# Removal of the early-stop build switch from all five engine programs of the backbone kernel

A Trainium2 kernel in raw Bass, reviewed for correctness before it was run.

## The reference

~~~python
import jax, jax.numpy as jnp
from jax import lax
import numpy as np
D_MODEL = 1024
BATCH = 1
SEQ = 256
DEPTH = 2
CTX_LEN = 256
GRID_W = 64
NORM_EPS = 1e-6
NEG_INF = -1e30
POOL_WINDOWS = (2, 4, 8, 16)
POOL_GROUPS = len(POOL_WINDOWS)
POOL_GROUP_DIM = D_MODEL // 16
POOL_DIM = POOL_GROUPS * POOL_GROUP_DIM
HEAD_DIM = 64
ATTN_HEADS = D_MODEL // 128
ATTN_KV_HEADS = ATTN_HEADS // 4
Q_PER_KV = ATTN_HEADS // ATTN_KV_HEADS
ATTN_DIM = ATTN_HEADS * HEAD_DIM
KV_DIM = ATTN_KV_HEADS * HEAD_DIM
ATTN_WINDOW = 128
ATTN_BLOCK = 128
ROPE_BASE = 10000.0
ROPE_AXIS_DIM = HEAD_DIM // 2
HG_HEADS = 4
HG_DIM = 64
HG_WIDTH = HG_HEADS * HG_DIM
HG_CHUNK = 64
MIX_WIDTH = POOL_DIM + ATTN_DIM + HG_WIDTH
IN_SIZES = (POOL_DIM, ATTN_DIM, KV_DIM, KV_DIM, HG_WIDTH, HG_WIDTH, HG_WIDTH, HG_WIDTH, HG_WIDTH)
IN_SPLITS = tuple(sum(IN_SIZES[:i + 1]) for i in range(len(IN_SIZES) - 1))
IN_COLS = sum(IN_SIZES)
N_GROUPS = 4
EXPERTS_PER_GROUP = 8
N_EXPERTS = N_GROUPS * EXPERTS_PER_GROUP
TOP_K = 2
EXPERT_HIDDEN = D_MODEL // 2
MOE_BLOCK = 256
kernel_name = 'hybrid_pool_swa_hgrn2_hmoe_dit'
def rms_norm(t, g):
    tf = t.astype(jnp.float32)
    y = tf * lax.rsqrt(jnp.mean(tf * tf, axis=-1, keepdims=True) + NORM_EPS)
    return (y * g.astype(jnp.float32)).astype(t.dtype)
def modulate(t, g, shift, scale):
    return rms_norm(t, g) * (1.0 + scale) + shift
def to_heads(t, n):
    return t.reshape(t.shape[0], t.shape[1], n, t.shape[-1] // n)
def axial_rope(n_rows):
    row = jnp.repeat(jnp.arange(n_rows, dtype=jnp.float32), GRID_W)
    col = jnp.tile(jnp.arange(GRID_W, dtype=jnp.float32), n_rows)
    inv = ROPE_BASE ** (-jnp.arange(0, ROPE_AXIS_DIM, 2, dtype=jnp.float32) / ROPE_AXIS_DIM)
    ang = jnp.concatenate([row[:, None] * inv, col[:, None] * inv], axis=-1)
    return jnp.cos(ang), jnp.sin(ang)
def apply_rope(t, cos, sin):
    tf = t.astype(jnp.float32)
    half = HEAD_DIM // 2
    t1, t2 = tf[..., :half], tf[..., half:]
    c, s = cos[:, None, :], sin[:, None, :]
    return jnp.concatenate([t1 * c - t2 * s, t2 * c + t1 * s], axis=-1).astype(t.dtype)
def pool_mixer(u, pool_w, pool_scale):
    B_, L, _ = u.shape
    uf = u.astype(jnp.float32)
    cs = jnp.concatenate([jnp.zeros((B_, 1, POOL_DIM), jnp.float32), jnp.cumsum(uf, axis=1)], axis=1)
    t = jnp.arange(L)
    means = []
    for gi, w in enumerate(POOL_WINDOWS):
        lo = jnp.clip(t - (w - 1) // 2, 0, L)
        hi = jnp.clip(t + w // 2 + 1, 0, L)
        csg = cs[..., gi * POOL_GROUP_DIM:(gi + 1) * POOL_GROUP_DIM]
        means.append((csg[:, hi] - csg[:, lo]) / (hi - lo).astype(jnp.float32)[None, :, None])
    pooled = jnp.concatenate(means, axis=-1) - uf
    y = jnp.einsum('blgc,gcd->blgd', pooled.reshape(B_, L, POOL_GROUPS, POOL_GROUP_DIM),
                   pool_w.astype(jnp.float32))
    return y.reshape(B_, L, POOL_DIM) * pool_scale.astype(jnp.float32)
def windowed_sink_attention(q, k, v, kc, vc, sink):
    B_, L = q.shape[:2]
    nb = L // ATTN_BLOCK
    scale = HEAD_DIM ** -0.5
    qb = q.reshape(B_, nb, ATTN_BLOCK, ATTN_KV_HEADS, Q_PER_KV, HEAD_DIM)
    def band_blocks(t):
        tp = jnp.pad(t, ((0, 0), (ATTN_BLOCK, ATTN_BLOCK), (0, 0), (0, 0)))
        tp = tp.reshape(B_, nb + 2, ATTN_BLOCK, ATTN_KV_HEADS, HEAD_DIM)
        return jnp.concatenate([tp[:, :-2], tp[:, 1:-1], tp[:, 2:]], axis=2)
    kb, vb = band_blocks(k), band_blocks(v)
    q_pos = jnp.arange(L).reshape(nb, ATTN_BLOCK)
    k_pos = jnp.arange(nb)[:, None] * ATTN_BLOCK - ATTN_BLOCK + jnp.arange(3 * ATTN_BLOCK)[None, :]
    band = ((jnp.abs(q_pos[:, :, None] - k_pos[:, None, :]) <= ATTN_WINDOW)
            & (k_pos[:, None, :] >= 0) & (k_pos[:, None, :] < L))
    s_loc = jnp.einsum('bnqkgd,bnskd->bkgnqs', qb, kb).astype(jnp.float32) * scale
    s_loc = jnp.where(band, s_loc, NEG_INF)
    s_ctx = jnp.einsum('bnqkgd,bckd->bkgnqc', qb, kc).astype(jnp.float32) * scale
    sink_l = jnp.broadcast_to(sink.astype(jnp.float32).reshape(1, ATTN_KV_HEADS, Q_PER_KV, 1, 1, 1),
                              s_loc.shape[:-1] + (1,))
    p = jax.nn.softmax(jnp.concatenate([s_loc, s_ctx, sink_l], axis=-1), axis=-1)
    n_loc = 3 * ATTN_BLOCK
    n_ctx = kc.shape[1]
    p_loc = p[..., :n_loc].astype(v.dtype)
    p_ctx = p[..., n_loc:n_loc + n_ctx].astype(v.dtype)
    o = (jnp.einsum('bkgnqs,bnskd->bnqkgd', p_loc, vb)
         + jnp.einsum('bkgnqc,bckd->bnqkgd', p_ctx, vc))
    return o.reshape(B_, L, ATTN_DIM)
def context_attention(qc, kc, vc, sink):
    B_, C = qc.shape[:2]
    qb = qc.reshape(B_, C, ATTN_KV_HEADS, Q_PER_KV, HEAD_DIM)
    s = jnp.einsum('bqkgd,bckd->bkgqc', qb, kc).astype(jnp.float32) * (HEAD_DIM ** -0.5)
    sink_c = jnp.broadcast_to(sink.astype(jnp.float32).reshape(1, ATTN_KV_HEADS, Q_PER_KV, 1, 1),
                              s.shape[:-1] + (1,))
    p = jax.nn.softmax(jnp.concatenate([s, sink_c], axis=-1), axis=-1)[..., :C]
    o = jnp.einsum('bkgqc,bckd->bqkgd', p.astype(vc.dtype), vc)
    return o.reshape(B_, C, ATTN_DIM)
def gla_chunk_scan(q, k, v, log_f, s0):
    B_, L, H, _ = q.shape
    dv = v.shape[-1]
    nc = L // HG_CHUNK
    def chunks(t):
        return t.astype(jnp.float32).reshape(B_, nc, HG_CHUNK, H, t.shape[-1]).transpose(1, 0, 3, 2, 4)
    tri = jnp.tril(jnp.ones((HG_CHUNK, HG_CHUNK), bool))[:, :, None]
    def step(S, inp):
        qi, ki, vi, gi = inp
        b = jnp.cumsum(gi, axis=2)
        diff = b[:, :, :, None, :] - b[:, :, None, :, :]
        decay = jnp.exp(jnp.where(tri, diff, NEG_INF))
        scores = jnp.einsum('bhtd,bhsd,bhtsd->bhts', qi, ki, decay)
        o = (jnp.einsum('bhts,bhsv->bhtv', scores, vi)
             + jnp.einsum('bhtd,bhdv->bhtv', qi * jnp.exp(b), S))
        b_end = b[:, :, -1:, :]
        S_new = (jnp.exp(b_end[:, :, 0, :])[..., None] * S
                 + jnp.einsum('bhsd,bhsv->bhdv', ki * jnp.exp(b_end - b), vi))
        return S_new, o
    s_fin, oc = lax.scan(step, s0.astype(jnp.float32), (chunks(q), chunks(k), chunks(v), chunks(log_f)))
    return oc.transpose(1, 0, 3, 2, 4).reshape(B_, L, H, dv), s_fin
def hgrn_forget(z, lb):
    f = lb + (1.0 - lb) * jax.nn.sigmoid(z)
    return jnp.log(f), (1.0 - lb) * jax.nn.sigmoid(-z)
def hgrn_prepare(parts, lb_f, lb_b):
    hq, hi, hzf, hzb, hgate = parts
    heads = lambda t: to_heads(t.astype(jnp.float32), HG_HEADS)
    q = jax.nn.silu(heads(hq))
    v = heads(hi)
    gf, kf = hgrn_forget(heads(hzf), lb_f.reshape(HG_HEADS, HG_DIM))
    gb, kb = hgrn_forget(heads(hzb), lb_b.reshape(HG_HEADS, HG_DIM))
    return q, v, gf, kf, gb, kb, heads(hgate)
def hgrn_readout(o, gate, norm_g):
    B_, L = o.shape[:2]
    return (rms_norm(o, norm_g) * jax.nn.silu(gate)).reshape(B_, L, HG_WIDTH)
def hgrn_mixer(lat_parts, ctx_parts, lb_f, lb_b, norm_g, ctx_out):
    q, v, gf, kf, gb, kb, gate = hgrn_prepare(lat_parts, lb_f, lb_b)
    qc, vc, gfc, kfc, gbc, kbc, gatec = hgrn_prepare(ctx_parts, lb_f, lb_b)
    rev = lambda t: jnp.flip(t, axis=1)
    s0 = jnp.zeros((q.shape[0], HG_HEADS, HG_DIM, HG_DIM), jnp.float32)
    oc_f, sc_f = gla_chunk_scan(qc, kfc, vc, gfc, s0)
    oc_b, sc_b = gla_chunk_scan(rev(qc), rev(kbc), rev(vc), rev(gbc), s0)
    o_f, _ = gla_chunk_scan(q, kf, v, gf, sc_f)
    o_b, _ = gla_chunk_scan(rev(q), rev(kb), rev(v), rev(gb), sc_b)
    out = hgrn_readout(o_f + rev(o_b), gate, norm_g)
    out_c = hgrn_readout(oc_f + rev(oc_b), gatec, norm_g) if ctx_out else None
    return out, out_c
def token_mixers(p, pc, pool_w, pool_scale, q_norm_g, k_norm_g, sink, lb_f, lb_b, hg_norm_g,
                 cos, sin, ctx_out):
    u, q, k, v, hq, hi, hzf, hzb, hgate = jnp.split(p, IN_SPLITS, axis=-1)
    uc, qc, kc, vc, hqc, hic, hzfc, hzbc, hgatec = jnp.split(pc, IN_SPLITS, axis=-1)
    dt = p.dtype
    a = pool_mixer(u, pool_w, pool_scale)
    q = apply_rope(rms_norm(to_heads(q, ATTN_HEADS), q_norm_g), cos, sin)
    k = apply_rope(rms_norm(to_heads(k, ATTN_KV_HEADS), k_norm_g), cos, sin)
    v = to_heads(v, ATTN_KV_HEADS)
    kc = rms_norm(to_heads(kc, ATTN_KV_HEADS), k_norm_g)
    vc = to_heads(vc, ATTN_KV_HEADS)
    b = windowed_sink_attention(q, k, v, kc, vc, sink)
    c_lat, c_ctx = hgrn_mixer((hq, hi, hzf, hzb, hgate), (hqc, hic, hzfc, hzbc, hgatec),
                              lb_f, lb_b, hg_norm_g, ctx_out)
    mix = jnp.concatenate([a.astype(dt), b.astype(dt), c_lat.astype(dt)], axis=-1)
    if not ctx_out:
        return mix, None
    ac = pool_mixer(uc, pool_w, pool_scale)
    bc = context_attention(rms_norm(to_heads(qc, ATTN_HEADS), q_norm_g), kc, vc, sink)
    mixc = jnp.concatenate([ac.astype(dt), bc.astype(dt), c_ctx.astype(dt)], axis=-1)
    return mix, mixc
def expert_ffn(h, expert_idx, gate_w, w_gate, w_up, w_down):
    T, D = h.shape
    A = T * TOP_K
    flat_e = expert_idx.reshape(-1)
    order = jnp.argsort(flat_e)
    sorted_e = flat_e[order]
    counts = jnp.bincount(flat_e, length=N_EXPERTS)
    padded = ((counts + MOE_BLOCK - 1) // MOE_BLOCK) * MOE_BLOCK
    padded_end = jnp.cumsum(padded)
    padded_start = padded_end - padded
    start = jnp.cumsum(counts) - counts
    dest = padded_start[sorted_e] + (jnp.arange(A) - start[sorted_e])
    n_blocks = -(-A // MOE_BLOCK) + N_EXPERTS
    P = n_blocks * MOE_BLOCK
    token_sorted = (order // TOP_K).astype(jnp.int32)
    token_of_slot = jnp.zeros((P,), jnp.int32).at[dest].set(token_sorted)
    block_expert = jnp.minimum(
        jnp.searchsorted(padded_end, jnp.arange(n_blocks) * MOE_BLOCK, side='right'), N_EXPERTS - 1)
    xs = h[token_of_slot].reshape(n_blocks, MOE_BLOCK, D)
    def run(args):
        xb, e = args
        hid = jax.nn.silu(xb @ w_gate[e]) * (xb @ w_up[e])
        return hid @ w_down[e]
    ys = lax.map(run, (xs, block_expert)).reshape(P, D)
    contrib = ys[dest].astype(jnp.float32) * gate_w.reshape(-1)[order][:, None]
    return jax.ops.segment_sum(contrib, token_sorted, num_segments=T).astype(h.dtype)
def hier_moe(h, wg, bg, we, be, w_gate, w_up, w_down):
    T = h.shape[0]
    lg = (h @ wg + bg).astype(jnp.float32)
    pg = jax.nn.softmax(lg, axis=-1)
    _, g_idx = lax.top_k(lg, 1)
    p_grp = jnp.take_along_axis(pg, g_idx, axis=-1)
    le = (h @ we + be).astype(jnp.float32).reshape(T, N_GROUPS, EXPERTS_PER_GROUP)
    le = jnp.take_along_axis(le, g_idx[:, :, None], axis=1)[:, 0]
    pe = jax.nn.softmax(le, axis=-1)
    w_top, e_top = lax.top_k(pe, TOP_K)
    w_top = w_top / jnp.sum(w_top, axis=-1, keepdims=True)
    expert_idx = g_idx * EXPERTS_PER_GROUP + e_top
    return expert_ffn(h, expert_idx, p_grp * w_top, w_gate, w_up, w_down)
def setup_inputs(seed: int = 0) -> dict:
    key = jax.random.key(seed)
    ks = jax.random.split(key, 24)
    f32 = jnp.float32
    d = D_MODEL
    def nrm(k, shape, s):
        return jax.random.normal(k, shape, f32) * s
    return {
        'x': nrm(ks[0], (BATCH, SEQ, d), 1.0),
        'c': nrm(ks[1], (BATCH, d), 1.0),
        'ctx': nrm(ks[2], (BATCH, CTX_LEN, d), 1.0),
        'c_ctx': nrm(ks[3], (d,), 1.0),
        'norm1_g': 1.0 + nrm(ks[4], (DEPTH, d), 0.05),
        'norm2_g': 1.0 + nrm(ks[5], (DEPTH, d), 0.05),
        'ada_w': nrm(ks[6], (DEPTH, d, 6 * d), 0.5 * d ** -0.5),
        'ada_b': nrm(ks[7], (DEPTH, 6 * d), 0.02),
        'w_in': nrm(ks[8], (DEPTH, d, IN_COLS), d ** -0.5),
        'w_out': nrm(ks[9], (DEPTH, MIX_WIDTH, d), MIX_WIDTH ** -0.5),
        'pool_w': nrm(ks[10], (DEPTH, POOL_GROUPS, POOL_GROUP_DIM, POOL_GROUP_DIM), POOL_GROUP_DIM ** -0.5),
        'pool_scale': 1.0 + nrm(ks[11], (DEPTH, POOL_DIM), 0.1),
        'q_norm_g': 1.0 + nrm(ks[12], (DEPTH, HEAD_DIM), 0.05),
        'k_norm_g': 1.0 + nrm(ks[13], (DEPTH, HEAD_DIM), 0.05),
        'attn_sink': nrm(ks[14], (DEPTH, ATTN_HEADS), 0.5),
        'hgrn_lb': nrm(ks[15], (DEPTH, 2, HG_WIDTH), 0.5),
        'hgrn_norm_g': 1.0 + nrm(ks[16], (DEPTH, HG_DIM), 0.05),
        'router_group_w': nrm(ks[17], (DEPTH, d, N_GROUPS), d ** -0.5),
        'router_group_b': nrm(ks[18], (DEPTH, N_GROUPS), 0.01),
        'router_expert_w': nrm(ks[19], (DEPTH, d, N_EXPERTS), d ** -0.5),
        'router_expert_b': nrm(ks[20], (DEPTH, N_EXPERTS), 0.01),
        'expert_w_gate': nrm(ks[21], (DEPTH, N_EXPERTS, d, EXPERT_HIDDEN), d ** -0.5),
        'expert_w_up': nrm(ks[22], (DEPTH, N_EXPERTS, d, EXPERT_HIDDEN), d ** -0.5),
        'expert_w_down': nrm(ks[23], (DEPTH, N_EXPERTS, EXPERT_HIDDEN, d), EXPERT_HIDDEN ** -0.5),
    }
def reference(x, c, ctx, c_ctx, norm1_g, norm2_g, ada_w, ada_b, w_in, w_out, pool_w, pool_scale,
              q_norm_g, k_norm_g, attn_sink, hgrn_lb, hgrn_norm_g, router_group_w, router_group_b,
              router_expert_w, router_expert_b, expert_w_gate, expert_w_up, expert_w_down):
    B_, L, _ = x.shape
    C = ctx.shape[1]
    n_rows = L // GRID_W
    cos, sin = axial_rope(n_rows)
    sm = jax.nn.softmax(hgrn_lb.astype(jnp.float32), axis=0)
    lb_all = jnp.cumsum(sm, axis=0) - sm[0]
    s_lat = jax.nn.silu(c)
    s_ctx = jax.nn.silu(c_ctx)
    for l in range(DEPTH):
        ctx_out = l < DEPTH - 1
        mod = (s_lat @ ada_w[l] + ada_b[l])[:, None, :]
        modc = s_ctx @ ada_w[l] + ada_b[l]
        sh1, sc1, g1, sh2, sc2, g2 = jnp.split(mod, 6, axis=-1)
        csh1, csc1, cg1, csh2, csc2, cg2 = jnp.split(modc, 6, axis=-1)
        h = modulate(x, norm1_g[l], sh1, sc1)
        hc = modulate(ctx, norm1_g[l], csh1, csc1)
        mix, mixc = token_mixers(h @ w_in[l], hc @ w_in[l], pool_w[l], pool_scale[l], q_norm_g[l],
                                 k_norm_g[l], attn_sink[l], lb_all[l, 0], lb_all[l, 1], hgrn_norm_g[l],
                                 cos, sin, ctx_out)
        x = x + g1 * (mix @ w_out[l])
        h2 = modulate(x, norm2_g[l], sh2, sc2).reshape(B_ * L, D_MODEL)
        moe_args = (router_group_w[l], router_group_b[l], router_expert_w[l], router_expert_b[l],
                    expert_w_gate[l], expert_w_up[l], expert_w_down[l])
        if ctx_out:
            ctx = ctx + cg1 * (mixc @ w_out[l])
            h2c = modulate(ctx, norm2_g[l], csh2, csc2).reshape(B_ * C, D_MODEL)
            y = hier_moe(jnp.concatenate([h2, h2c], axis=0), *moe_args)
            x = x + g2 * y[:B_ * L].reshape(B_, L, D_MODEL)
            ctx = ctx + cg2 * y[B_ * L:].reshape(B_, C, D_MODEL)
        else:
            y = hier_moe(h2, *moe_args)
            x = x + g2 * y.reshape(B_, L, D_MODEL)
    return x
_drawn_inputs = setup_inputs
def setup_inputs(seed=0):
    import zlib
    import numpy as np
    out = dict(_drawn_inputs(seed))
    spreads = {}
    factors = {'norm1_g': 3.452,
     'q_norm_g': 8.0,
     'k_norm_g': 8.0,
     'attn_sink': 8.0,
     'hgrn_lb': 6.455,
     'hgrn_norm_g': 5.697,
     'router_group_b': 23.582,
     'router_expert_b': 23.249}
    for name, (base, spread) in spreads.items():
        noise = np.random.default_rng([zlib.crc32(name.encode()), seed]).standard_normal(out[name].shape)
        drawn = base * np.exp(spread * noise) if base else spread * noise
        out[name] = __import__('jax').numpy.asarray(drawn.astype(out[name].dtype))
    for name, factor in factors.items():
        out[name] = (out[name] * factor).astype(out[name].dtype)
    return out
~~~

## The kernel before

This version passed the check below.

Parts that the change does not touch are left out, as marked.

~~~python
from contextlib import ExitStack
import numpy as np
import concourse.bass as bass
from concourse import mybir
F32 = mybir.dt.float32
BF16 = mybir.dt.bfloat16
I8 = mybir.dt.int8
I32 = mybir.dt.int32
U32 = mybir.dt.uint32
ALU = mybir.AluOpType
ACT = mybir.ActivationFunctionType
AX = mybir.AxisListType.X
P = 128
DEPTH = 2
D = 1024
KT = D // P
CTX = 256
SEQ = 256
T = CTX + SEQ
NT = T // P
EPS = 1e-6
IN_COLS = 2304
HEADS, HD = 8, 64
LEVELS = 7
CAP = 64
E = 32
GROUPS, EPG = 4, 8
HID = 512
SLOT = 12288
FMIN = float(2.0 ** -63)
BIG = 4096.0
NEG = -3.0e38
RH, TOK, CH, BB, KK, EL = 0, 4096, 8192, 13312, 15360, 17408
ARENA = 21504
RT, RTAB = EL, EL + 1536
NB = E + 15
NBT = 2 * NB
SC, PT, OSB = 8192, 10240, 11264
QTO, KTO, PO = 20480, 22528, 23552
WOUT = SLOT
C_ID, C_BLK, C_ONE, C_IOTA, C_TOK, C_HALF, C_COS, C_SIN = 0, 128, 256, 384, 448, 452, 453, 581
NCF = 709
B_ID, B_ONE, B_TRI, B_BAND = 0, 128, 256, 384
NCB = 896
WIN = [("u", 0, 256, [(0, 256)]),
# ... lines 46 to 50 left out
WIN_AT = {name: (i, off, w) for i, (name, off, w, _) in enumerate(WIN)}
# ... lines 52 to 65 left out
def backbone(nc, x_in, c_in, ctx_in, cctx_in, norm1_g, norm2_g, ada_w, ada_b, w_in, w_out, pool_w,
             pool_scale, q_norm_g, k_norm_g, attn_sink, hgrn_lb, hgrn_norm_g, rg_w, rg_b, re_w, re_b,
             ew_gate, ew_up, ew_down, const_f, const_b, const_mask, const_cnt, out):
    with ExitStack() as ctx:
        def sb(name, shape, dt=F32):
            return ctx.enter_context(nc.sbuf_tensor(name, shape, dt))
        def sem(name):
            return ctx.enter_context(nc.semaphore(name))
# ... lines 74 to 116 left out
        ps = ctx.enter_context(nc.psum_tensor("ps", [P, 8, 512], F32))
        rows_d = nc.dram_tensor("rows_d", (P, P), F32, kind="Internal").ap()
        h2_d = [nc.dram_tensor(f"h2_d{l}", (2 * (T if l == 0 else SEQ), 512), F32, kind="Internal").ap()
                for l in range(DEPTH)]
        y_d = [nc.dram_tensor(f"y_d{l}", (4 * (T if l == 0 else SEQ), 512), F32, kind="Internal").ap()
# ... lines 122 to 144 left out
        PADL = 272
# ... lines 146 to 244 left out
        s_ix = layered("s_ix", 1)
        s_ovi = layered("s_ovi", 1)
        s_gi = layered("s_gi", 32)
        s_si = layered("s_si", 32)
        s_gt = layered("s_gt", 32)
        s_gtc = layered("s_gtc", 32)
        s_gu = layered("s_gu", 32)
        s_sil = layered("s_sil", 32)
        s_hid = layered("s_hid", 32)
        s_ht = layered("s_ht", 32)
        s_htc = layered("s_htc", 32)
        s_dn = layered("s_dn", 32)
        s_y = layered("s_y", 32)
        s_x2 = layered("s_x2", 4)
        s_wgu = [layered(f"s_wgu{q}", 512) for q in range(2)]
        s_wdn = [layered(f"s_wdn{q}", 256) for q in range(2)]
        s_xg = [layered(f"s_xg{q}", 256) for q in range(2)]
        s_scat = [layered(f"s_scat{q}", 256) for q in range(2)]
        s_ov, s_ovw, s_ovx, s_ovs = (sems(n) for n in ("s_ov", "s_ovw", "s_ovx", "s_ovs"))
        s_yl = [sem(f"s_yl{q}") for q in range(2)]
        block = ctx.enter_context(nc.Block())
        QTL = [[0, 1, 2, 3], [2, 3]]
        T0 = [0, CTX]
        TK = [T, SEQ]
        NOV = [2 * n // CAP - 1 for n in TK]
        JMAX = [n // CAP - 1 for n in TK]
# ... lines 271 to 277 left out
        def units(l, step):
            every = [(t, h) for t in QTL[l] for h in range(HEADS)]
            n = len(every) // 8
            return [(step * n + i, t, h) for i, (t, h) in enumerate(every[step * n:(step + 1) * n])]
        def seln(l):
            return selb[:, 0:len(QTL[l])]
        def count(l, n, eng):
            return sum(g[2] == eng for g in in_groups(l)[:n])
        @block.sync
        def _(sp):
            def one(w, l, e):
                return w[l, e] if type(e) is int else w[l, bass.ds(e, 1)].rearrange("o a b -> (o a) b")
            def load_gu(l, e, q, s):
                for j, w in enumerate((ew_gate, ew_up)):
                    sp.dma_start(wt[:, q * SLOT + j * 4096:q * SLOT + (j + 1) * 4096].rearrange("p (k n) -> p k n", k=KT),
                                 one(w, l, e).rearrange("(k p) n -> p k n", p=P)).then_inc(s, 16)
            def load_dn(l, e, q, s):
                sp.dma_start(wt[:, q * SLOT + 8192:(q + 1) * SLOT].rearrange("p (k n) -> p k n", k=4),
                             one(ew_down, l, e).rearrange("(k p) n -> p k n", p=P)).then_inc(s, 16)
# ... lines 297 to 308 left out
            for l in range(DEPTH):
                for i, (name, off, w, srcs) in enumerate(WIN):
                    a = 0
                    for (c0, cw) in srcs:
# ... lines 313 to 315 left out
                        a += cw
                sp.wait_ge(s_ip.h, s_ip.at(l, len(in_groups(l))))
                sp.dma_start(wt[:, WOUT:WOUT + KT * D].rearrange("p (k n) -> p k n", k=KT),
                             w_out[l].rearrange("(k p) n -> p k n", p=P)).then_inc(s_wout, 16)
                load_gu(l, 0, 0, s_wgu[0].h)
                sp.wait_ge(s_hm.h, s_hm.at(l, 2))
                if l == 0:
                    sp.wait_ge(s_rd, 16)
                for v in range(4):
                    for s in range(2):
                        if l == 0 or s == 1:
                            r0 = (l * 4 + v) * 16 + s * 8
                            sp.dma_start(row[v][s], rows_d[r0:r0 + 8, :].rearrange("a b -> (a b)").partition_broadcast(P)
                                         ).then_inc(s_row.h, 16)
                sp.wait_ge(s_otc.h, s_otc.at(l, len(QTL[l])))
                load_dn(l, 0, 0, s_wdn[0].h)
                if not STOP:
                    sp.wait_ge(s_op.h, s_op.at(l, 2 * len(QTL[l])))
                    load_gu(l, 1, 1, s_wgu[1].h)
                    load_dn(l, 1, 1, s_wdn[1].h)
                    with sp.Fori(1, E // 2) as i:
                        for q in range(2):
                            sp.wait_ge(s_gu.h, s_gu.at(l, 2 * i + q - 1))
                            load_gu(l, 2 * i + q, q, s_wgu[q].h)
                            sp.wait_ge(s_dn.h, s_dn.at(l, 2 * i + q - 1))
                            load_dn(l, 2 * i + q, q, s_wdn[q].h)
                    sp.wait_ge(s_dn.h, s_dn.at(l, E))
                    sp.wait_ge(s_ovi.h, s_ovi.at(l, 1))
                    n_ov = sp.value_load(ovi[0:1, 0:1], min_val=0, max_val=NOV[l])
                    with sp.Fori(0, NOV[l]) as j:
                        with sp.If(j < n_ov):
                            e = sp.value_load(ovi[0:1, bass.ds(j + 1, 1)], min_val=0, max_val=E - 1)
                            sp.wait_ge(s_ov[l], 11 * j + 1)
                            load_gu(l, e, 0, s_ovw[l])
                            load_dn(l, e, 0, s_ovw[l])
                    for q in range(2):
                        sp.wait_ge(s_scat[q].h, s_scat[q].at(l, 16 * E // 2))
                    sp.wait_ge(s_ov[l], 11 * n_ov + 1)
                    for n, t in enumerate(QTL[l]):
                        if n >= 2:
                            sp.wait_ge(s_x2.h, s_x2.at(l, n - 1))
                        sp.dma_start(yb[:, n % 2], y_d[l].rearrange("(k t p two) n -> t p k (two n)", k=2, p=P, two=2)[t - T0[l] // P]
                                     ).then_inc(s_yl[n % 2], 16)
                    if l == 1:
                        for n in range(2):
                            sp.wait_ge(s_x2.h, s_x2.at(l, n + 1))
                            sp.dma_start(out[0, n * P:(n + 1) * P, :], x[:, 2 + n, :]).then_inc(s_out, 16)
                        sp.wait_ge(s_out, 32)
                if STOP:
                    sp.wait_ge(s_x1.h, s_x1.at(0, 8))
                    sp.dma_start(out.rearrange("b (t p) n -> p (b t) n", p=P), x[:, 2:4, :]).then_inc(s_out, 16)
                    sp.wait_ge(s_out, 16)
                    break
        @block.tensor
        def _(pe):
            mm = nc.tensor.matmul
            pe.wait_ge(s_cf, 16)
            pe.wait_ge(s_rows, 16 * 9)
            nc.tensor.transpose(ps[:, 6, 0:96], ar[0:96, TOK:TOK + P], ident[0:96, 0:96])
            nc.tensor.transpose(ps[:, 6, 96:158], ar[0:62, TOK + P:TOK + 2 * P], ident[0:62, 0:62]).then_inc(s_vt, 1)
            pe.wait_ge(s_silc, 1)
            for l in range(DEPTH):
                with pe.Fori(0, 2) as i:
                    for q in range(6):
                        pe.wait_ge(s_adaw[q], 32 * l + 16 * i + 16)
                        for j in range(4):
                            for k in range(KT):
                                ins = mm(ps[:, 7 - l, bass.ds(i * 48 + q * 8 + j * 2, 2)],
                                         wt[:, q * 4096 + k * 512 + j * P:q * 4096 + k * 512 + (j + 1) * P],
                                         silc[:, k, :], start=(k == 0), stop=(k == KT - 1))
# ... lines 386 to 388 left out
            for l in range(DEPTH):
                t0 = T0[l]
                pe.wait_ge(s_xn.h, s_xn.at(l, NT))
                for k in range(KT):
# ... lines 393 to 401 left out
                for n, (name, i, _) in enumerate(groups):
                    gi, off, w = WIN_AT[name]
                    if n >= 4:
                        e = groups[n - 4][2]
                        h = s_ipa if e == "a" else s_ipv
                        pe.wait_ge(h.h, h.at(l, count(l, n - 3, e)))
                    pe.wait_ge(s_win[gi], (l + 1) * 16 * len(WIN[gi][3]))
                    W = wt[:, off:off + KT * w].rearrange("p (k n) -> p k n", k=KT)
                    for k in range(KT):
# ... lines 411 to 420 left out
                for j in range(5):
                    b = 4 + (j + 2) % 4
                    tiles = QTL[l] if j < 4 else range(NT)
                    pe.wait_ge(s_qr.h, s_qr.at(l, NT))
                    if j == 2 or j == 3:
# ... lines 426 to 467 left out
                for step in range(LEVELS + 1):
                    pe.wait_ge(s_elm.h, s_elm.at(l, step + 1))
                    buf = (step + 1) % 2
                    for n in range(0, len(QTL[l]), 2):
                        if step:
                            pe.wait_ge(s_sc.h, s_sc.at(l, (step - 1) * len(QTL[l]) + n + 2))
                        q = hq if step == 0 else el[:, buf, 1]
                        for j in range(4):
                            c, i = QTL[l][n] + j // 2, j % 2
                            for odd in range(2):
                                r = 64 * odd
                                ins = mm(ps[:, QTL[l][n] + odd, j * P:(j + 1) * P], el[r:r + 64, buf, 0, i, c * P:(c + 1) * P],
                                         q[r:r + 64, i, c * P:(c + 1) * P], start=True, stop=True)
                                if j == 3:
# ... lines 482 to 489 left out
                for c in range(NT):
                    pe.wait_ge(s_kd.h, s_kd.at(l, 2))
                    pe.wait_ge(s_sc.h, s_sc.at(l, 8 * len(QTL[l])))
                    for j in range(4):
                        ins = nc.tensor.transpose(ps[:, c, j * P:(j + 1) * P], sg[:, j // 2, j % 2, c * P:(c + 1) * P], ident)
# ... lines 495 to 507 left out
                qd = a_(EL, 2048).rearrange("p (d i t) -> p d i t", d=2, i=2)
                for c in QTL[l]:
                    for h in range(4):
                        r = 64 * (h % 2)
# ... lines 512 to 521 left out
                    mm(ps[:, i, t0:T], cf[:, C_BLK:C_BLK + P], a_(EL + 2048 + 512 * i, 512)[:, t0:T], start=True, stop=True).then_inc(s_ms.h, 1)
                pe.wait_ge(s_hm.h, s_hm.at(l, 2))
                pe.wait_ge(s_otc.h, s_otc.at(l, len(QTL[l])))
                pe.wait_ge(s_plm.h, s_plm.at(l, 2))
                pe.wait_ge(s_wout, 16 * (l + 1))
                n = 0
                for t in QTL[l]:
                    for hf in range(2):
                        if n >= 4:
                            pe.wait_ge(s_x1.h, s_x1.at(l, n - 3))
                        for k in range(KT):
                            ins = mm(ps[:, 4 + n % 4, :], mixT[:, k, t * P:(t + 1) * P],
                                     wt[:, WOUT + k * D + hf * 512:WOUT + k * D + (hf + 1) * 512], start=(k == 0), stop=(k == KT - 1))
                        ins.then_inc(s_op.h, 1)
                        n += 1
                if STOP:
                    break
                ta = t0 // P
                nt = NT - ta
                pe.wait_ge(s_h2.h, s_h2.at(l, nt))
                for k in range(KT):
                    if k >= 4:
                        h = s_t2a if k % 2 else s_t2v
                        pe.wait_ge(h.h, h.at(l, k // 2 - 1))
                    for t in QTL[l]:
                        ins = nc.tensor.transpose(ps[:, k % 4, t * P:(t + 1) * P], tok[:, t, k * P:(k + 1) * P], ident)
                    ins.then_inc(s_t2.h, 1)
                pe.wait_ge(s_t2v.h, s_t2v.at(l, 4))
                pe.wait_ge(s_t2a.h, s_t2a.at(l, 4))
                for t in QTL[l]:
                    for k in range(KT):
                        ins = mm(ps[:, 4, t * 36:(t + 1) * 36], hT[:, k, t * P:(t + 1) * P], wr[:, k, :], start=(k == 0), stop=(k == KT - 1))
                ins.then_inc(s_lg.h, 1)
                S = seln(l)
# ... lines 556 to 588 left out
                def expert(i, q, last):
                    e = 2 * i + q
                    pe.wait_ge(s_gtc.h, s_gtc.at(l, e + 1))
                    pe.wait_ge(s_wgu[q].h, s_wgu[q].at(l, 32 * i + 32))
                    gate_up(q, q * SLOT, s_gu.h)
                    if not last:
                        pe.wait_ge(s_xg[1 - q].h, s_xg[1 - q].at(l, 16 * i + 16 * (q + 1) if q == 1 else 16 * i + 16))
                        gather_T(1 - q, xg[:, 1 - q], s_gt.h)
                    pe.wait_ge(s_hid.h, s_hid.at(l, e + 1))
                    hid_T(s_ht.h)
                    pe.wait_ge(s_htc.h, s_htc.at(l, e + 1))
                    pe.wait_ge(s_wdn[q].h, s_wdn[q].at(l, 16 * i + 16))
                    if type(i) is not int or i > 0:
                        pe.wait_ge(s_y.h, s_y.at(l, e - 1))
                    down(q, q * SLOT, s_dn.h)
                pe.wait_ge(s_xg[0].h, s_xg[0].at(l, 16))
                gather_T(0, xg[:, 0], s_gt.h)
                expert(0, 0, False)
                expert(0, 1, False)
                with pe.Fori(1, E // 2 - 1) as i:
                    expert(i, 0, False)
                    expert(i, 1, False)
                expert(E // 2 - 1, 0, False)
                expert(E // 2 - 1, 1, True)
                pe.wait_ge(s_y.h, s_y.at(l, E))
                pe.wait_ge(s_ovi.h, s_ovi.at(l, 1))
                n_ov = pe.value_load(ovi[0:1, 0:1], min_val=0, max_val=NOV[l])
                with pe.Fori(0, NOV[l]) as j:
                    with pe.If(j < n_ov):
                        pe.wait_ge(s_ovx[l], 16 * j + 16)
                        gather_T(0, xg[:, 0], s_ov[l])
                        pe.wait_ge(s_ov[l], 11 * j + 4)
                        pe.wait_ge(s_ovw[l], 48 * j + 48)
                        gate_up(0, 0, s_ov[l])
                        pe.wait_ge(s_ov[l], 11 * j + 7)
                        hid_T(s_ov[l])
                        pe.wait_ge(s_ov[l], 11 * j + 9)
                        down(0, 0, s_ov[l])
        @block.scalar
        def _(act):
            A = nc.scalar.activation
# ... lines 630 to 650 left out
            for l in range(DEPTH):
                t0 = T0[l]
                if l == 1:
                    act.wait_ge(s_x2.h, s_x2.at(0, 4))
                act.dma_start(gain[:, 0, :], q_norm_g[l].partition_broadcast(P)).then_inc(s_lw, 16)
                act.dma_start(gain[:, 1, :], k_norm_g[l].partition_broadcast(P)).then_inc(s_lw, 16)
# ... lines 657 to 683 left out
                na = 0
                for n, (name, i, e) in enumerate(in_groups(l)):
                    if e != "a":
                        continue
# ... lines 688 to 738 left out
                            sink_exp(*pend)
                        pend = un
                sink_exp(*pend)
                act.wait_ge(s_lv.h, s_lv.at(l, 7 * len(QTL[l])))
                act.wait_ge(s_elm.h, s_elm.at(l, 8))
                qd = a_(EL, 2048).rearrange("p (j t) -> p j t", j=4)
                A(qd[:, :, t0:T], bb[:].rearrange("p d i t -> p (d i) t")[:, :, t0:T], ACT.Exp).then_inc(s_qde.h, 1)
                for i in range(2):
                    act.wait_ge(s_o.h, s_o.at(l, 1))
                    A(a_(EL + 2048 + 512 * i, 512)[:, t0:T], ps[:, 2 + i, t0:T], ACT.Square).then_inc(s_osq.h, 1)
                for i in range(2):
                    r = a_(EL + 512 * i, 512)[:, t0:T]
                    act.wait_ge(s_ms.h, s_ms.at(l, i + 1))
                    link(A(r, ps[:, i, t0:T], ACT.Ln, scale=1.0 / HD, bias=epsc[:, 0:1]))
                    A(r, r, ACT.Exp, scale=-0.5).then_inc(s_r.h, 1)
                if STOP:
                    break
                ta = t0 // P
                for n, t in enumerate(QTL[l]):
                    act.wait_ge(s_x1.h, s_x1.at(l, 2 * n + 2))
                    if n:
                        act.wait_ge(s_ss2.h, s_ss2.at(l, n))
                    A(ps[:, 2:4, :].rearrange("p a n -> p (a n)"), x[:, t, :], ACT.Square, accum_out=ss[:, t:t + 1]).then_inc(s_ss2.h, 1)
                act.wait_ge(s_var2.h, s_var2.at(l, 1))
                A(rs[:, ta:], ss[:, ta:], ACT.Sqrt).then_inc(s_sq2.h, 1)
                for k in range(1, KT, 2):
                    act.wait_ge(s_t2.h, s_t2.at(l, k + 1))
                    A(hT[:, k, t0:T], ps[:, k % 4, t0:T], ACT.Copy).then_inc(s_t2a.h, 1)
                act.wait_ge(s_r1.h, s_r1.at(l, 1))
                g4 = a_(RT + 144, 16)[:, 4 * ta:]
                A(g4, g4, ACT.Exp).then_inc(s_r2.h, 1)
                act.wait_ge(s_r3.h, s_r3.at(l, 1))
# ... lines 771 to 778 left out
                def expert(i, q, last):
                    e = 2 * i + q
                    if not last:
                        act.wait_ge(s_gt.h, s_gt.at(l, e + 2))
                        if type(i) is not int or i > 0 or q:
                            act.wait_ge(s_gu.h, s_gu.at(l, e))
                        evac_hs(1 - q, s_gtc.h)
                    act.wait_ge(s_gu.h, s_gu.at(l, e + 1))
                    if type(i) is not int or i > 0 or q:
                        act.wait_ge(s_hid.h, s_hid.at(l, e))
                    silu(q, s_sil.h)
                    act.wait_ge(s_dn.h, s_dn.at(l, e + 1))
                    if type(i) is not int or i > 0:
                        act.wait_ge(s_scat[q].h, s_scat[q].at(l, 16 * i))
                    evac_y(q, s_y.h)
                act.wait_ge(s_gt.h, s_gt.at(l, 1))
                evac_hs(0, s_gtc.h)
                expert(0, 0, False)
                expert(0, 1, False)
                with act.Fori(1, E // 2 - 1) as i:
                    expert(i, 0, False)
                    expert(i, 1, False)
                expert(E // 2 - 1, 0, False)
                expert(E // 2 - 1, 1, True)
                act.wait_ge(s_scat[0].h, s_scat[0].at(l, 16 * E // 2))
                n_ov = act.value_load(ovi[0:1, 0:1], min_val=0, max_val=NOV[l])
                with act.Fori(0, NOV[l]) as j:
                    with act.If(j < n_ov):
                        act.wait_ge(s_ov[l], 11 * j + 3)
                        evac_hs(0, s_ov[l])
                        act.wait_ge(s_ov[l], 11 * j + 5)
                        silu(0, s_ov[l])
                        act.wait_ge(s_ov[l], 11 * j + 10)
                        evac_y(0, s_ov[l])
        @block.vector
        def _(v):
            V = nc.vector
# ... lines 816 to 848 left out
            for l in range(DEPTH):
# ... lines 850 to 876 left out
                V.reciprocal(q40, q40).then_inc(s_qsd.h, 1)
                v.wait_ge(s_ipa.h, s_ipa.at(l, count(l, len(in_groups(l)) - 4, "a")))
                if l == 1:
                    for d in range(2):
# ... lines 881 to 938 left out
                v.wait_ge(s_lw, 16 * 12 * (l + 1))
                v.wait_ge(s_ipa.h, s_ipa.at(l, count(l, len(in_groups(l)), "a")))
                V.tensor_tensor(el[:, 1, 0, :, t0:T], kk[:, 0, :, t0:T], kk[:, 1, :, t0:T], ALU.add).then_inc(s_elm.h, 1)
                pend = None
                for step in range(LEVELS + 1):
                    if step:
# ... lines 945 to 950 left out
                        K = halves(el[:, b, 0, :, t0:T])
# ... lines 952 to 954 left out
                        V.tensor_tensor(el[:, b, 1, :, t0:T], el[:, b, 1, :, t0:T], hq[:, :, t0:T], ALU.mult).then_inc(s_elm.h, 1)
                    for n, c in enumerate(QTL[l]):
                        v.wait_ge(s_lv.h, s_lv.at(l, step * len(QTL[l]) + n + 1))
                        src = ps[:, c, :].rearrange("p (h t) -> p h t", h=4)
                        if step == 0:
                            V.tensor_tensor(sc[:, c], src, ident.unsqueeze(1).to_broadcast([P, 4, P]), ALU.mult).then_inc(s_sc.h, 1)
                        else:
                            if n == 0:
                                v.wait_ge(s_sc.h, s_sc.at(l, step * len(QTL[l])))
                            V.copy_predicated(sc[:, c], mask[:, step - 1].unsqueeze(1).to_broadcast([P, 4, P]), src).then_inc(s_sc.h, 1)
                    for un in units(l, step):
# ... lines 966 to 984 left out
                for d, order in ((0, (0, 1, 2, 3)), (1, (1, 0, 3, 2))):
                    U = ps[:, d, :].rearrange("p (c i v) -> p c i v", c=NT, i=2)
# ... lines 987 to 993 left out
                for i in range(2):
                    r = a_(EL + 512 * i, 512)[:, t0:T]
                    v.wait_ge(s_r.h, s_r.at(l, i + 1))
                    link(V.tensor_tensor(r, r, ps[:, 2 + i, t0:T], ALU.mult))
                    V.scalar_tensor_tensor(out=mixT[:, 6 + i, t0:T], in0=r, scalar=cols[:, 60 + l:61 + l], in1=hg[:, i, t0:T],
                                           op0=ALU.mult, op1=ALU.mult).then_inc(s_hm.h, 1)
                v.wait_ge(s_row.h, s_row.at(l, 16 * (8 if l == 0 else 4)))
                n = 0
                for t in QTL[l]:
                    for hf in range(2):
                        tmp = a_(EL + 1024 + 512 * (n % 2), 512)
                        v.wait_ge(s_op.h, s_op.at(l, n + 1))
                        link(V.tensor_tensor(tmp, ps[:, 4 + n % 4, :], row[0][t // 2][:, hf * 512:(hf + 1) * 512], ALU.mult))
                        V.tensor_tensor(x[:, t, hf * 512:(hf + 1) * 512], x[:, t, hf * 512:(hf + 1) * 512], tmp, ALU.add).then_inc(s_x1.h, 1)
                        n += 1
                if STOP:
                    break
                ta = t0 // P
                nt = NT - ta
                v.wait_ge(s_ss2.h, s_ss2.at(l, nt))
                V.tensor_scalar(ss[:, ta:], ss[:, ta:], 1.0 / D, EPS, ALU.mult, ALU.add).then_inc(s_var2.h, 1)
                v.wait_ge(s_sq2.h, s_sq2.at(l, 1))
                link(V.reciprocal(rs[:, ta:], rs[:, ta:]))
                for t in QTL[l]:
                    link(V.scalar_tensor_tensor(out=tok[:, t, :], in0=x[:, t, :], scalar=rs[:, t:t + 1], in1=row[1][t // 2], op0=ALU.mult, op1=ALU.mult))
                    V.tensor_tensor(tok[:, t, :], tok[:, t, :], row[2][t // 2], ALU.add).then_inc(s_h2.h, 1)
                for k in range(0, KT, 2):
                    v.wait_ge(s_t2.h, s_t2.at(l, k + 1))
                    V.tensor_copy(hT[:, k, t0:T], ps[:, k % 4, t0:T]).then_inc(s_t2v.h, 1)
                iota = cf[:, C_IOTA:C_IOTA + 64]
                def rt(off, n):
                    return a_(RT + off, n)
                L = rt(0, 36 * nt).rearrange("p (t n) -> p t n", t=nt)
# ... lines 1027 to 1081 left out
                J = JMAX[l]
# ... lines 1083 to 1132 left out
                link(V.tensor_copy(ovf[:, 0:1], inc[0:1, E - 1:E]))
                V.tensor_copy(ovi[:], ovf[:]).then_inc(s_ovi.h, 1)
                v.wait_ge(s_tbm.h, s_tbm.at(l, 1))
                V.tensor_scalar(idg[:], ps[:, 6, 0:NB], 2.0, cf[:, C_HALF:C_HALF + 1], ALU.mult, ALU.add)
# ... lines 1137 to 1142 left out
                def expert(i, q):
# ... lines 1144 to 1149 left out
                    if type(i) is not int or i > 0 or q:
                        v.wait_ge(s_dn.h, s_dn.at(l, e))
                    evac_hT(s_htc.h)
                expert(0, 0)
                expert(0, 1)
                with v.Fori(1, E // 2) as i:
                    expert(i, 0)
                    expert(i, 1)
                v.wait_ge(s_dn.h, s_dn.at(l, E))
                v.wait_ge(s_ovi.h, s_ovi.at(l, 1))
                n_ov = v.value_load(ovi[0:1, 0:1], min_val=0, max_val=NOV[l])
                with v.Fori(0, NOV[l]) as j:
                    with v.If(j < n_ov):
                        v.wait_ge(s_ov[l], 11 * j + 6)
                        hidden(0, s_ov[l])
                        v.wait_ge(s_ov[l], 11 * j + 8)
                        evac_hT(s_ov[l])
                for n, t in enumerate(QTL[l]):
                    v.wait_ge(s_yl[n % 2], 16 * (n // 2 + 1 + 2 * l))
                    y0, y1 = yb[:, n % 2, 0], yb[:, n % 2, 1]
                    link(V.tensor_scalar(y0, y0, gw[:, t, 0:1], None, ALU.mult))
                    link(V.scalar_tensor_tensor(out=y0, in0=y1, scalar=gw[:, t, 1:2], in1=y0, op0=ALU.mult, op1=ALU.add))
                    link(V.tensor_tensor(y0, y0, row[3][t // 2], ALU.mult))
                    V.tensor_tensor(x[:, t, :], x[:, t, :], y0, ALU.add).then_inc(s_x2.h, 1)
        @block.gpsimd
        def _(g):
            G = nc.gpsimd
            link = chain(g, s_pool)
            for l in range(DEPTH):
                t0 = T0[l]
                if l == 1:
                    g.wait_ge(s_x2.h, s_x2.at(0, 4))
                if l == 0:
                    g.wait_ge(s_rvs, 1)
# ... lines 1184 to 1187 left out
                N = 4 * PADL
# ... lines 1189 to 1237 left out
                for step in range(1, LEVELS + 1):
                    b = (step + 1) % 2
                    m = 1 << (step - 1)
                    nb = (T - t0) // (2 * m)
                    if step >= 2:
                        g.wait_ge(s_lv.h, s_lv.at(l, (step - 1) * len(QTL[l])))
                    def halves(a):
                        return a.rearrange("p i (n h m) -> p i n h m", h=2, m=m)
                    K, Q = halves(el[:, b, 0, :, t0:T]), halves(el[:, b, 1, :, t0:T])
                    bf, bw = halves(bb[:, 0, :, t0:T]), halves(bb[:, 1, :, t0:T])
                    rf = bf[:, :, :, 0, m - 1:m].to_broadcast([P, 2, nb, m])
                    rw = bw[:, :, :, 1, 0:1].to_broadcast([P, 2, nb, m])
                    G.tensor_tensor(K[:, :, :, 0, :], rf, bf[:, :, :, 0, :], ALU.subtract)
                    G.tensor_tensor(K[:, :, :, 1, :], rw, bw[:, :, :, 1, :], ALU.subtract)
                    G.tensor_tensor(Q[:, :, :, 1, :], bf[:, :, :, 1, :], rf, ALU.subtract)
                    G.tensor_tensor(Q[:, :, :, 0, :], bw[:, :, :, 0, :], rw, ALU.subtract).then_inc(s_elx.h, 1)
                if STOP:
                    break
                for n, t in enumerate(QTL[l]):
                    g.wait_ge(s_h2.h, s_h2.at(l, n + 1))
                    g.dma_start(h2_d[l].rearrange("(t p two) n -> t p (two n)", p=P, two=2)[n], tok[:, t, :]).then_inc(s_h2d.h, 16)
                g.wait_ge(s_h2d.h, s_h2d.at(l, 16 * len(QTL[l])))
                g.wait_ge(s_ix.h, s_ix.at(l, 1))
                rows = 2 * TK[l]
                def gather(e, q, s):
                    G.tensor_copy(idgc[:, q:q + 1], idg[:, e:e + 1] if type(e) is int else idg[:, bass.ds(e, 1)]).then_inc(s_gi.h, 1)
                    g.wait_ge(s_gi.h, s_gi.at(l, e + 1))
                    g.sem_inc(s_go, 1)
                    gather_dma(q, s)
                def gather_dma(q, s):
                    g.indirect_dma_start(xg[:, q], None, h2_d[l], bass.IndirectOffsetOnAxis(ap=idgc[:, q:q + 1], axis=0),
                                         bounds_check=rows - 1, oob_is_err=False).then_inc(s, 16)
                def scatter(e, q, s):
                    G.tensor_copy(idsc[:, q:q + 1], ids[:, e:e + 1] if type(e) is int else ids[:, bass.ds(e, 1)]).then_inc(s_si.h, 1)
                    g.wait_ge(s_si.h, s_si.at(l, e + 1))
                    g.sem_inc(s_go, 1)
                    scatter_dma(q, s)
                def scatter_dma(q, s):
                    g.indirect_dma_start(y_d[l], bass.IndirectOffsetOnAxis(ap=idsc[:, q:q + 1], axis=0), ysb[:, q], None,
                                         bounds_check=2 * rows - 1, oob_is_err=False).then_inc(s, 16)
                def expert(i, q, last):
                    e = 2 * i + q
                    g.wait_ge(s_y.h, s_y.at(l, e + 1))
                    if type(i) is not int or i > 0:
                        g.wait_ge(s_scat[q].h, s_scat[q].at(l, 16 * i))
                    scatter(e, q, s_scat[q].h)
                    if not last:
                        g.wait_ge(s_gt.h, s_gt.at(l, e + 1))
                        g.wait_ge(s_xg[q].h, s_xg[q].at(l, 16 * i + 16))
# ... lines 1287 to 1290 left out
                expert(0, 1, False)
                with g.Fori(1, E // 2 - 1) as i:
                    expert(i, 0, False)
                    expert(i, 1, False)
                expert(E // 2 - 1, 0, True)
                expert(E // 2 - 1, 1, True)
                g.wait_ge(s_scat[0].h, s_scat[0].at(l, 16 * E // 2))
                n_ov = g.value_load(ovi[0:1, 0:1], min_val=0, max_val=NOV[l])
                G.memset(junk[:], 0.0).then_inc(s_ov[l], 1)
                with g.Fori(0, NOV[l]) as j:
                    with g.If(j < n_ov):
                        g.wait_ge(s_ov[l], 11 * j + 1)
                        G.tensor_copy(idsc[:, 0:1], ids[:, bass.ds(j + E, 1)])
                        G.tensor_copy(idgc[:, 0:1], idg[:, bass.ds(j + E, 1)]).then_inc(s_ov[l], 1)
                        g.wait_ge(s_ov[l], 11 * j + 2)
                        g.sem_inc(s_go, 1)
                        gather_dma(0, s_ovx[l])
                        g.wait_ge(s_ov[l], 11 * j + 11)
                        g.sem_inc(s_go, 1)
                        scatter_dma(0, s_ovs[l])
                        g.wait_ge(s_ovs[l], 16 * j + 16)
                        G.tensor_tensor(junk[:], epsc[:], epsc[:], ALU.mult).then_inc(s_ov[l], 1)
STOP = 0
def constants():
    cf = np.zeros((P, NCF), np.float32)
    cf[:, C_ID:C_ID + P] = np.eye(P)
    cf[:64, C_BLK:C_BLK + 64] = 1
    cf[64:, C_BLK + 64:C_BLK + P] = 1
    cf[:, C_ONE:C_ONE + P] = 1
    cf[:, C_IOTA:C_IOTA + 64] = np.arange(64)
    cf[:, C_TOK:C_TOK + NT] = np.arange(P)[:, None] + P * np.arange(NT)
    cf[:, C_HALF] = np.arange(P) // 64
    pos = np.arange(SEQ)
    inv = (np.float32(10000.0) ** (-np.arange(0, 32, 2, dtype=np.float32) / np.float32(32))).astype(np.float32)
    ang = np.concatenate([(pos // 64).astype(np.float32)[:, None] * inv, (pos % 64).astype(np.float32)[:, None] * inv], 1)
    cos, sin = np.cos(ang).astype(np.float32), np.sin(ang).astype(np.float32)
    cos2 = np.concatenate([cos, cos], 1).reshape(2, P, 64)
    sin2 = np.concatenate([-sin, sin], 1).reshape(2, P, 64)
# ... lines 1329 to 1342 left out
    t = np.arange(256)
    for gi, w in enumerate((2, 4, 8, 16)):
        lo, hi = np.clip(t - (w - 1) // 2, 0, 256), np.clip(t + w // 2 + 1, 0, 256)
        cnt[64 * (gi % 2):64 * (gi % 2) + 64, gi // 2] = np.float32(1) / (hi - lo).astype(np.float32)
    return {"const_f": cf, "const_b": cb, "const_mask": mk.reshape(P, -1), "const_cnt": cnt.reshape(P, -1)}
_INS = ["x", "c", "ctx", "c_ctx", "norm1_g", "norm2_g", "ada_w", "ada_b", "w_in", "w_out", "pool_w", "pool_scale",
        "q_norm_g", "k_norm_g", "attn_sink", "hgrn_lb", "hgrn_norm_g", "router_group_w", "router_group_b",
        "router_expert_w", "router_expert_b", "expert_w_gate", "expert_w_up", "expert_w_down"]
def kernel(**inputs):
    import concourse.bacc as bacc
    from concourse.bass_utils import run_bass_kernel_spmd
    nc = bacc.Bacc("TRN2", target_bir_lowering=False, num_devices=1)
    arrays, args = {}, []
    given = {**{n: inputs[n] for n in _INS}, **constants()}
    for name, a in given.items():
        a = np.ascontiguousarray(a)
        arrays[f"in_{name}"] = a
        args.append(nc.dram_tensor(f"in_{name}", a.shape, mybir.dt.from_np(a.dtype), kind="ExternalInput").ap())
    out = nc.dram_tensor("out", (1, SEQ, D), F32, kind="ExternalOutput").ap()
# ... lines 1362 to 1365 left out
~~~

## The change

The kernel carried a module-level `STOP` switch that, when set, ended each engine's program after the first layer's attention residual and stored that state for inspection. The change deletes the switch and its branches in the sync, tensor, scalar, vector and gpsimd blocks. The former `if not STOP:` body in the sync block becomes straight-line code inside the layer loop. With the switch at 0 the emitted program is meant to be the same as before.

~~~diff
--- before.py
+++ after.py
@@ -328,45 +328,39 @@
                             sp.dma_start(row[v][s], rows_d[r0:r0 + 8, :].rearrange("a b -> (a b)").partition_broadcast(P)
                                          ).then_inc(s_row.h, 16)
                 sp.wait_ge(s_otc.h, s_otc.at(l, len(QTL[l])))
                 load_dn(l, 0, 0, s_wdn[0].h)
-                if not STOP:
-                    sp.wait_ge(s_op.h, s_op.at(l, 2 * len(QTL[l])))
-                    load_gu(l, 1, 1, s_wgu[1].h)
-                    load_dn(l, 1, 1, s_wdn[1].h)
-                    with sp.Fori(1, E // 2) as i:
-                        for q in range(2):
-                            sp.wait_ge(s_gu.h, s_gu.at(l, 2 * i + q - 1))
-                            load_gu(l, 2 * i + q, q, s_wgu[q].h)
-                            sp.wait_ge(s_dn.h, s_dn.at(l, 2 * i + q - 1))
-                            load_dn(l, 2 * i + q, q, s_wdn[q].h)
-                    sp.wait_ge(s_dn.h, s_dn.at(l, E))
-                    sp.wait_ge(s_ovi.h, s_ovi.at(l, 1))
-                    n_ov = sp.value_load(ovi[0:1, 0:1], min_val=0, max_val=NOV[l])
-                    with sp.Fori(0, NOV[l]) as j:
-                        with sp.If(j < n_ov):
-                            e = sp.value_load(ovi[0:1, bass.ds(j + 1, 1)], min_val=0, max_val=E - 1)
-                            sp.wait_ge(s_ov[l], 11 * j + 1)
-                            load_gu(l, e, 0, s_ovw[l])
-                            load_dn(l, e, 0, s_ovw[l])
+                sp.wait_ge(s_op.h, s_op.at(l, 2 * len(QTL[l])))
+                load_gu(l, 1, 1, s_wgu[1].h)
+                load_dn(l, 1, 1, s_wdn[1].h)
+                with sp.Fori(1, E // 2) as i:
                     for q in range(2):
-                        sp.wait_ge(s_scat[q].h, s_scat[q].at(l, 16 * E // 2))
-                    sp.wait_ge(s_ov[l], 11 * n_ov + 1)
-                    for n, t in enumerate(QTL[l]):
-                        if n >= 2:
-                            sp.wait_ge(s_x2.h, s_x2.at(l, n - 1))
-                        sp.dma_start(yb[:, n % 2], y_d[l].rearrange("(k t p two) n -> t p k (two n)", k=2, p=P, two=2)[t - T0[l] // P]
-                                     ).then_inc(s_yl[n % 2], 16)
-                    if l == 1:
-                        for n in range(2):
-                            sp.wait_ge(s_x2.h, s_x2.at(l, n + 1))
-                            sp.dma_start(out[0, n * P:(n + 1) * P, :], x[:, 2 + n, :]).then_inc(s_out, 16)
-                        sp.wait_ge(s_out, 32)
-                if STOP:
-                    sp.wait_ge(s_x1.h, s_x1.at(0, 8))
-                    sp.dma_start(out.rearrange("b (t p) n -> p (b t) n", p=P), x[:, 2:4, :]).then_inc(s_out, 16)
-                    sp.wait_ge(s_out, 16)
-                    break
+                        sp.wait_ge(s_gu.h, s_gu.at(l, 2 * i + q - 1))
+                        load_gu(l, 2 * i + q, q, s_wgu[q].h)
+                        sp.wait_ge(s_dn.h, s_dn.at(l, 2 * i + q - 1))
+                        load_dn(l, 2 * i + q, q, s_wdn[q].h)
+                sp.wait_ge(s_dn.h, s_dn.at(l, E))
+                sp.wait_ge(s_ovi.h, s_ovi.at(l, 1))
+                n_ov = sp.value_load(ovi[0:1, 0:1], min_val=0, max_val=NOV[l])
+                with sp.Fori(0, NOV[l]) as j:
+                    with sp.If(j < n_ov):
+                        e = sp.value_load(ovi[0:1, bass.ds(j + 1, 1)], min_val=0, max_val=E - 1)
+                        sp.wait_ge(s_ov[l], 11 * j + 1)
+                        load_gu(l, e, 0, s_ovw[l])
+                        load_dn(l, e, 0, s_ovw[l])
+                for q in range(2):
+                    sp.wait_ge(s_scat[q].h, s_scat[q].at(l, 16 * E // 2))
+                sp.wait_ge(s_ov[l], 11 * n_ov + 1)
+                for n, t in enumerate(QTL[l]):
+                    if n >= 2:
+                        sp.wait_ge(s_x2.h, s_x2.at(l, n - 1))
+                    sp.dma_start(yb[:, n % 2], y_d[l].rearrange("(k t p two) n -> t p k (two n)", k=2, p=P, two=2)[t - T0[l] // P]
+                                 ).then_inc(s_yl[n % 2], 16)
+                if l == 1:
+                    for n in range(2):
+                        sp.wait_ge(s_x2.h, s_x2.at(l, n + 1))
+                        sp.dma_start(out[0, n * P:(n + 1) * P, :], x[:, 2 + n, :]).then_inc(s_out, 16)
+                    sp.wait_ge(s_out, 32)
         @block.tensor
         def _(pe):
             mm = nc.tensor.matmul
             pe.wait_ge(s_cf, 16)
@@ -533,10 +527,8 @@
                             ins = mm(ps[:, 4 + n % 4, :], mixT[:, k, t * P:(t + 1) * P],
                                      wt[:, WOUT + k * D + hf * 512:WOUT + k * D + (hf + 1) * 512], start=(k == 0), stop=(k == KT - 1))
                         ins.then_inc(s_op.h, 1)
                         n += 1
-                if STOP:
-                    break
                 ta = t0 // P
                 nt = NT - ta
                 pe.wait_ge(s_h2.h, s_h2.at(l, nt))
                 for k in range(KT):
@@ -750,10 +742,8 @@
                     r = a_(EL + 512 * i, 512)[:, t0:T]
                     act.wait_ge(s_ms.h, s_ms.at(l, i + 1))
                     link(A(r, ps[:, i, t0:T], ACT.Ln, scale=1.0 / HD, bias=epsc[:, 0:1]))
                     A(r, r, ACT.Exp, scale=-0.5).then_inc(s_r.h, 1)
-                if STOP:
-                    break
                 ta = t0 // P
                 for n, t in enumerate(QTL[l]):
                     act.wait_ge(s_x1.h, s_x1.at(l, 2 * n + 2))
                     if n:
@@ -1005,10 +995,8 @@
                         v.wait_ge(s_op.h, s_op.at(l, n + 1))
                         link(V.tensor_tensor(tmp, ps[:, 4 + n % 4, :], row[0][t // 2][:, hf * 512:(hf + 1) * 512], ALU.mult))
                         V.tensor_tensor(x[:, t, hf * 512:(hf + 1) * 512], x[:, t, hf * 512:(hf + 1) * 512], tmp, ALU.add).then_inc(s_x1.h, 1)
                         n += 1
-                if STOP:
-                    break
                 ta = t0 // P
                 nt = NT - ta
                 v.wait_ge(s_ss2.h, s_ss2.at(l, nt))
                 V.tensor_scalar(ss[:, ta:], ss[:, ta:], 1.0 / D, EPS, ALU.mult, ALU.add).then_inc(s_var2.h, 1)
@@ -1250,10 +1238,8 @@
                     G.tensor_tensor(K[:, :, :, 0, :], rf, bf[:, :, :, 0, :], ALU.subtract)
                     G.tensor_tensor(K[:, :, :, 1, :], rw, bw[:, :, :, 1, :], ALU.subtract)
                     G.tensor_tensor(Q[:, :, :, 1, :], bf[:, :, :, 1, :], rf, ALU.subtract)
                     G.tensor_tensor(Q[:, :, :, 0, :], bw[:, :, :, 0, :], rw, ALU.subtract).then_inc(s_elx.h, 1)
-                if STOP:
-                    break
                 for n, t in enumerate(QTL[l]):
                     g.wait_ge(s_h2.h, s_h2.at(l, n + 1))
                     g.dma_start(h2_d[l].rearrange("(t p two) n -> t p (two n)", p=P, two=2)[n], tok[:, t, :]).then_inc(s_h2d.h, 16)
                 g.wait_ge(s_h2d.h, s_h2d.at(l, 16 * len(QTL[l])))
@@ -1309,9 +1295,8 @@
                         g.sem_inc(s_go, 1)
                         scatter_dma(0, s_ovs[l])
                         g.wait_ge(s_ovs[l], 16 * j + 16)
                         G.tensor_tensor(junk[:], epsc[:], epsc[:], ALU.mult).then_inc(s_ov[l], 1)
-STOP = 0
 def constants():
     cf = np.zeros((P, NCF), np.float32)
     cf[:, C_ID:C_ID + P] = np.eye(P)
     cf[:64, C_BLK:C_BLK + 64] = 1
~~~

## The check

The check is the build for the chip, then a run in the instruction-level simulator with its race detector on. The run must end, and the outputs must be finite and agree with the reference within bounds. The ways it can end:

A. it passes
B. a data race: two accesses to the same memory (SBUF, PSUM or DRAM) that nothing orders, a PSUM bank conflict among them
C. a semaphore race: a wait that different increments can meet, or an increment or clear that is not ordered with a wait and can change what the wait sees
D. deadlock or hang: instructions wait on each other for ever, whether the build finds the cycle, the simulator stops, or the run times out
E. NaN or inf turns up in an output or on the way
F. wrong values: finite, but they differ from the reference by more than the check allows
G. a read of memory that was never written or still holds another tile's data, or an access out of bounds
H. the build refuses the kernel: no space, an operand or instruction that the hardware rules do not allow, or a check of the builder such as low-precision accumulation
I. the chip stops the program with an error

## The review, before the run

**What kind of change this is.** `STOP` is a Python module constant, set by `STOP = 0`. Every visible use is a Python `if`, evaluated while the program is traced. With 0, `if not STOP:` was always taken, and each `if STOP:` branch or `break` emitted nothing. The question is whether the de-indented body is the same instruction sequence, and whether any name or nesting was lost.

**Sync block, line by line.**
- The wait on `s_op`, the loads of expert 1 into slot 1, the `Fori(1, E // 2)` loop, the overflow loop, the `s_scat` and `s_ov` waits, the `yb` loads and the `out` stores keep their order.
- `sp.wait_ge(s_dn.h, s_dn.at(l, 2 * i + q - 1))` and the following `load_dn` stay inside both the `Fori` and the `for q` loop.
- `sp.wait_ge(s_dn.h, s_dn.at(l, E))` is outside the loop in both versions.
- `sp.wait_ge(s_ov[l], 11 * n_ov + 1)` stays after the overflow loop, outside `sp.If`.
- `sp.wait_ge(s_out, 32)` stays under `if l == 1`.

**Slot reuse in `wt`.**
- `WOUT = SLOT`, so w_out occupies slot 1. The load of expert 1 still waits for `2 * len(QTL[l])` increments of `s_op`, one per output-projection group.
- For expert e = 2i+q, reuse waits on `s_gu` and `s_dn` at e-1. That is the completion of expert e-2, the previous owner of the slot.

**Counts.**
- `s_wgu[q]`: one load before the loop plus 15 trips gives 16 loads of 32, which is 512, the layered total. `s_wdn[q]`: 16 loads of 16 gives 256.
- `s_ov`: the initial memset gives 1. The visible waits then follow one chain: Pool to 2, gather_T to 3, evac_hs to 4, gate_up to 5, silu to 6, hidden to 7, hid_T to 8, evac_hT to 9, down to 10, evac_y to 11, and the closing Pool multiply to 12. That equals 11(j+1)+1, and sync's exit wait `11 * n_ov + 1` matches it.
- `s_ovw`: two gate/up loads and one down load make 48 per trip, as the tensor engine expects.
- `s_yl`: layer 0 gives two loads per parity and layer 1 gives one. The waits 16, 32 and then 48 fit `n // 2 + 1 + 2 * l`.
- `s_out`: two stores of 16 meet the wait for 32. Both stores wait on `s_x2` first.

**Other engines.** Each removed branch was a `break` at the level of the layer loop, between two complete statements. The following statements (`ta = t0 // P` on tensor, scalar and vector, and the `h2_d` store loop on gpsimd) keep their indentation. No semaphore increment or `link` stood in a removed branch. The only removed instructions were the debug store on sync, which waited on `s_x1` and was never emitted at 0.

**PSUM, races, layouts, numerics.** No operand, bank, start/stop flag, dtype or wait value changes. The emitted stream is that of the version that passed, so race and value behaviour carry over. No buffer gains a new reader or writer.

**Least trusted place.** The deletion of `STOP = 0` itself. A surviving reference in the lines left out would raise `NameError` when the kernel is traced. The visible uses form one complete mechanism: one exit point per engine, five engines, and one matching debug store. In the visible engine programs every exit stands after the last work needed for `s_x1`. A second stop level would show as a comparison such as `STOP == 2`, and every visible use is a plain truth test. `constants()` and the visible part of `kernel()` do not name it. The hidden parts cannot be checked directly, so a small chance remains for a refused build.

Chances: A 96%, B 0.5%, C 0.5%, D 0.5%, E 0.2%, F 0.5%, G 0.3%, H 1.3%, I 0.2%.

Forecast: A

## The result

The version passed the check.

## Why

The change removes a Python-level switch. With `STOP = 0`, the branch `if not STOP:` was always taken while the program was traced, and each `if STOP:` branch emitted nothing. By the lines shown, the instructions after the edit are those of the version that already passed this check. The result agrees, although no comparison of the two instruction streams is shown. These are the places where the edit could most easily have gone wrong.

**A surviving use of the name.** The line `STOP = 0` is gone, so any use still reached while the engine programs are traced would have raised a `NameError` before the build finished. The pass rules that out for all code that runs, including the lines left out above.

**The slot that w_out shares.** `WOUT = SLOT`, and w_out fills 8 × 1024 = 8192 columns from there. `load_gu(l, 1, 1, s_wgu[1].h)` writes 2 × 4096 columns from the same start, so it covers w_out exactly. The line `sp.wait_ge(s_op.h, s_op.at(l, 2 * len(QTL[l])))` holds that load until every output-projection group is done. It stood first inside the deleted `if`. Had it gone with the `if`, the load would have raced with the matmuls that read w_out.

**The nesting of the expert loop.** Both waits and both loads remain inside `for q in range(2)` and inside `Fori(1, E // 2)`. Per layer and slot that makes 1 + 15 loads, or 16 × 32 = 512 on `s_wgu[q]` and 16 × 16 = 256 on `s_wdn[q]`, the layered totals. If the last `load_dn` had slipped out of the `q` loop, only slot 1 would get new down weights. The tensor engine would then wait for ever at `s_wdn[0]`, which needs `16 * i + 16`.

**Reuse of a slot by a later expert.** For e = 2i + q, the waits on `s_gu` and `s_dn` ask for a count of e − 1, which covers experts 0 to e − 2. Expert e − 2 is the slot's previous owner.

**The overflow loop.** `s_ov` starts at 1 with the memset and gains 11 per trip, so `sp.wait_ge(s_ov[l], 11 * n_ov + 1)` is met exactly after the last trip. That wait still stands outside the loop and outside `sp.If`.

**The end of the layer.** `sp.wait_ge(s_out, 32)` stays under `if l == 1`. One level further out, sync would wait in layer 0 for increments that only its own later stores in layer 1 produce, and it would never go on.

**The other four engines.** Each lost a two-line `if STOP: break` between complete statements, and the following statements keep their indentation in the layer loop.

The evidence leaves some things open. No run above shows the value of `n_ov`, so whether the overflow body executed is unknown. The lines left out are covered only by the pass itself. The slips described above were not run.

## On a chip

No chip run is shown, so timing and errors on silicon remain open, as they were for the version before. By the code the edit adds no access, wait or increment, so it gives no new reason for the chip to behave differently from that version.

## The review in hindsight

The review was right, and one early step decided it: it saw that `STOP` is a Python constant "evaluated while the program is traced". That reduced the question to whether the de-indented sync body kept its order and nesting. It then checked this statement by statement and confirmed the counts of `s_wgu`, `s_wdn`, `s_ov`, `s_yl` and `s_out`.

It also placed its least trust where the real risk lay, in the deletion of the name itself. It said openly that the lines left out could hide another use, and the pass closed that for executed code.

One sentence is loose. "No semaphore increment or `link` stood in a removed branch" holds for the tensor, scalar, vector and gpsimd blocks. The removed sync branch held a store with `.then_inc(s_out, 16)`. That store was never emitted at 0, so no count changes. With the switch set, the store would have run, but `sp.wait_ge(s_out, 32)`, which stood under `if not STOP:`, would not have been emitted.

## What to carry to other kernels

When a build-time switch is deleted, check three things: that no use of the name survives in code that is traced, that the kept branch has the same order and nesting as before, and that nothing in the dropped branch was ever emitted. In a block that is re-indented, look first at waits that stand at the edge of a loop or an `if`, because one level of indentation can turn a met wait into an endless one or leave a buffer unguarded. Recounting the increments per loop against the totals catches an increment whose number of runs changed, but not a wait that moved, so the place of each wait has to be read as well.
